# A change to a kernel

A Trainium2 kernel in raw Bass. Each change is traced through the code before it is run; then its result is given, and at the end why.

## The inputs

From the reference program:

~~~python
D_MODEL = 2048
BATCH = 1
SEQ = 256
DEPTH = 1
DEC_BATCH = 8
DEC_SEQ = 4
PAST_LEN = 1024
PAGE_SIZE = 128
MIX_WIDTH = D_MODEL
A_WIDTH = MIX_WIDTH // 2
A_GROUPS = 8
A_CH = A_WIDTH // A_GROUPS
A_CHUNK = 128
B_WIDTH = MIX_WIDTH - A_WIDTH
B_HEADS = 8
B_HEAD_DIM = B_WIDTH // B_HEADS
B_KV_HEADS = 2
B_GQA = B_HEADS // B_KV_HEADS
IDX_HEADS = 16
IDX_DIM = 64
TOPK_MAX = 256
Q_BLOCK = 128
REL_BUCKETS = 32
REL_MAX_DIST = 128
MEM_LEN = 256
MEM_HEADS = 4
MEM_HEAD_DIM = 128
MEM_WIDTH = MEM_HEADS * MEM_HEAD_DIM
N_GROUPS = 4
EXPERTS_PER_GROUP = 4
N_EXPERTS = N_GROUPS * EXPERTS_PER_GROUP
TOP_K_IN_GROUP = 2
EXPERT_FF = 512
EPS = 1e-6
IN_SIZES = (A_WIDTH, A_WIDTH, B_HEADS * B_HEAD_DIM, B_KV_HEADS * B_HEAD_DIM, B_KV_HEADS * B_HEAD_DIM, IDX_HEADS * IDX_DIM, IDX_DIM, IDX_HEADS)
IN_COLS = 2 * A_WIDTH + B_HEADS * B_HEAD_DIM + 2 * B_KV_HEADS * B_HEAD_DIM + IDX_HEADS * IDX_DIM + IDX_DIM + IDX_HEADS
kernel_name = 'hymba_gmlp_dsa_hmoe_decode_step'
~~~

The reference program's inputs, by name, type and shape:

~~~text
x_prompt: float32 [1, 256, 2048]
x_sample: float32 [8, 4, 2048]
cache_k: float32 [1, 80, 128, 2, 128]
cache_v: float32 [1, 80, 128, 2, 128]
cache_idx_k: float32 [1, 80, 128, 64]
cache_mem_k: float32 [1, 8, 256, 4, 128]
cache_mem_v: float32 [1, 8, 256, 4, 128]
page_table: int32 [8, 8]
mem_prompt: float32 [1, 256, 2048]
norm_mix: float32 [1, 2048]
w_in: float32 [1, 2048, 4688]
a_vnorm: float32 [1, 8, 128]
a_ws: float32 [1, 8, 128, 128]
a_b: float32 [1, 8, 128]
b_qnorm: float32 [1, 128]
b_knorm: float32 [1, 128]
rel_bias: float32 [32, 8]
w_out: float32 [1, 2048, 2048]
norm_mem: float32 [1, 2048]
mem_wq: float32 [1, 2048, 512]
mem_wk: float32 [1, 2048, 512]
mem_wv: float32 [1, 2048, 512]
mem_qnorm: float32 [1, 128]
mem_knorm: float32 [1, 128]
mem_wo: float32 [1, 512, 2048]
norm_ffn: float32 [1, 2048]
w_group: float32 [1, 2048, 4]
b_group: float32 [1, 4]
w_router: float32 [1, 2048, 16]
b_router: float32 [1, 16]
w_gate: float32 [1, 16, 2048, 512]
w_up: float32 [1, 16, 2048, 512]
w_down: float32 [1, 16, 512, 2048]
~~~

## The kernel

This version passes the check below. Parts that the changes do not touch are left out, as marked.

~~~python
import numpy as np
import concourse.bass as bass
from concourse import mybir
from contextlib import ExitStack
F32 = mybir.dt.float32
I32 = mybir.dt.int32
U32 = mybir.dt.uint32
ALU = mybir.AluOpType
ACT = mybir.ActivationFunctionType
AX = mybir.AxisListType
D = 2048
T = 256
NB, NS = 8, 4
R = NB * NS
# ... lines 15 to 17 left out
PAST, PAGE = 1024, 128
NPAGE = PAST // PAGE
NKEY = PAST + NS
# ... lines 21 to 26 left out
BIG = 1.0e30
TAKEN = -3.0e38
SCALE = 128.0 ** -0.5
ROWS = (128, 128, R)
# ... lines 31 to 33 left out
for _name, _w in (("ident", 128), ("tril", 128), ("rank", 128), ("ones", 128), ("causal", 128),
                  ("blk", 128), ("pick", 256), ("wmask", 256), ("newmask", 64), ("newcausal", 4),
                  ("relmask", 32), ("tok", 3), ("sub", 1), ("page", 8), ("iota_e", 16), ("iota_b", 8), ("fold", 32), ("iota_r", 64), ("half", 1)):
# ... lines 37 to 40 left out
BUCKET_COLS = NKEY + 384
# ... lines 42 to 46 left out
def shape_constants():
# ... lines 48 to 52 left out
    put("ident", (p == f).astype(np.float32))
# ... lines 54 to 56 left out
    put("causal", np.where(f <= p, 0, -BIG).astype(np.float32))
    put("blk", ((p // 4 == f // 4) & (f % 4 <= p % 4)).astype(np.float32))
    r, b, h, q = np.ogrid[0:32, 0:8, 0:8, 0:4]
    put("pick", ((r == b * 4 + q) & (h >= 0)).astype(np.float32).reshape(32, 256))
# ... lines 61 to 65 left out
    put("newcausal", np.where(s <= r % 4, 0, -BIG).astype(np.float32))
# ... lines 67 to 75 left out
    put("half", (p >= 64).astype(np.float32))
    put("fold", (p % 32 == np.arange(32)[None, :]).astype(np.float32))
    bk = np.zeros((128, BUCKET_COLS), np.float32)
    for qq in range(4):
        bu = t5_bucket(PAST + qq - np.arange(NKEY))
        bk[qq * 32 + bu, np.arange(NKEY)] = 1
    bu = t5_bucket(255 - np.arange(384))
    bk[bu, NKEY + np.arange(384)] = 1
    return c, bk
def decode_step(nc, consts, buckets, x_prompt, x_sample, cache_k, cache_v, cache_idx_k, cache_mem_k,
# ... lines 86 to 90 left out
    with ctx:
# ... lines 92 to 100 left out
        ring = sb("ring", 6 * MSLOT)
        def slot(i):
            return ring[:, (i % NSLOT) * SLOT:(i % NSLOT + 1) * SLOT].rearrange("p (k n) -> p k n", k=4)
        cursor = [NSLOT * SLOT]
        def early(w):
            at = cursor[0]
            cursor[0] += w
# ... lines 108 to 117 stand in the diff
        QZ, gav, gavS, Wz, SBLK = early(512), early(1024), early(256), early(256), early(256)
        SBLKn = early(256)
        biasSm, TOEP = early(NKEY), early(384)
        qiTs = early(512).rearrange("p (b x) -> p b x", b=8)
        X = sb("X", 6144)
        hx = X[:, :].rearrange("p (t d) -> p t d", t=3)
        Kt = X[:, 0:2048]
        biasT = X[:, 2048:4096].rearrange("p (h k) -> p h k", h=8)
        workS = X[:, 4096:4096 + NKEY]
        workP = X[:, 5136:5136 + 512].rearrange("p (t k) -> p t k", t=2)
# ... lines 128 to 130 left out
        stageK = nT_[:, 0:4096]
# ... lines 132 to 136 left out
        XN = XNN[:, 0:4400]
# ... lines 138 to 140 left out
        PB = XN[:, 0:2 * NKEY].rearrange("p (b k) -> p b k", b=2)
        PTs = XN[:, 2 * NKEY:2 * NKEY + 2304].rearrange("p (b k) -> p b k", b=2)
# ... lines 143 to 151 left out
        vS = sb("vS", 256)
        kTs = sb("kTs", 64)
# ... lines 154 to 165 left out
        def cc(name, rows=128):
            at, w = CONST_COLS[name]
            return cst[0:rows, at:at + w]
        ident = cc("ident")
        PS = ctx.enter_context(nc.psum_tensor("PS", [128, 8, 512], F32))
# ... lines 171 to 173 left out
        def S(name):
            if name not in sems:
                sems[name] = ctx.enter_context(nc.semaphore(name))
            return sems[name]
# ... lines 178 to 186 left out
        ITEM_OF = {(k, c): n for n, (k, c, _) in enumerate(ITEMS)}
        NITEM = len(ITEMS)
        N_OUT, N_MQ = ITEM_OF["out", 0], ITEM_OF["mq", 0]
        GROUPS = {("in", 7): 3, ("in", 8): 3, ("in", 6): 2, ("in", 4): 3, ("in", 5): 3,
                  ("in", 0): 3, ("in", 1): 3, ("mk", 0): 2, ("mq", 0): 3}
        AFTER = {n: ([("item", n - 1)] if ITEMS[n - 1][:2] in GROUPS else []) for n in range(1, N_OUT)}
# ... lines 193 to 199 left out
        AFTER[N_OUT - 1] += [("item", N_OUT - 1)]
        INSIDE = {(4, 4 + u): [("pair", u)] for u in range(8)}
        INSIDE.update({(4, 12): [("new", 0)], (4, 13): [("keys", 0)], (4, 14): [("raw", 0)], (4, 15): [("keys", 1)]})
        AFTER[4].remove(("item", 3))
        INSIDE[5, 3] = [("item", 3)]
        for b in range(6):
            INSIDE[5, 4 + 2 * b] = [("weigh", b), ("raw", b + 1)]
            INSIDE[5, 5 + 2 * b] = [("keys", b + 2)]
# ... lines 208 to 210 left out
        STEP_GROUPS = dict(index_weights=1, spatial_weights=3, spatial=5, memory_rows=8, bias_tables=3,
                           pair=2, new=1, keys=1, raw=2, weigh=0, fold=1)
        def groups_through(step):
            count = 0
            for n in range(N_OUT):
                steps = [("fold", n - 1)] * (n - 1 in FOLDED)
                steps += [what for kt in range(KT) for what in INSIDE.get((n, kt), [])]
                for what in AFTER[n]:
                    steps += [("fold", N_OUT - 1), what] if what == ("item", N_OUT - 1) else [what]
                for what in steps:
                    if what[0] == "item":
                        count += GROUPS[ITEMS[what[1]][:2]]
                    else:
                        count += STEP_GROUPS[what if isinstance(what, str) else what[0]]
                    if what == step:
                        return count
            return count + 1
        UNITS = [(t, h, 128 * (t + 1)) for t in range(2) for h in range(8)]
        RELU = XN[:, 0:1024].rearrange("p (b k) -> p b k", b=2)
        RELS = XN[0:64, 2048:2048 + 2 * PAST].rearrange("p (b k) -> p b k", b=2)
        RELN = small[0:64, 320:352]
        wiS = small[0:R, 0:64]
# ... lines 233 to 237 left out
        sq_sums = small[:, 200:212].rearrange("p (t c) -> p t c", t=3)
        PN = sb("PN", 64)
        relR, relX = relS[:, 0:8], relS[:, 8:40]
        abS = abP[:, 8:10]
        memX = stageM.rearrange("p (t d) -> p t d", t=2)
        idxP = stageM.rearrange("p (b r x) -> p b r x", b=8, r=4)
        kiTc = Kt[:, 0:1024].rearrange("p (b k) -> p b k", b=2)
# ... lines 245 to 254 stand in the diff
        mvv = mv[:, :].rearrange("p (t c) -> p t c", t=2)
        mkTv = mkT[:, :].rearrange("p (h k) -> p h k", h=4)
        mqTv = mqT[:, :].rearrange("p (h t) -> p h t", h=4)
        SQv = SQ[:, :].rearrange("p (u k) -> p u k", u=4)
        PTU = XN[:, 3584:4096].rearrange("p (u c k) -> p u c k", u=2, c=2)
        def mem_keys(b):
            at = b % 5
            x = XN[:, 1024 * at:1024 * at + 1024] if at < 2 else nT_[:, 4 * NT + 1024 * (at - 2):4 * NT + 1024 * (at - 1)]
            return x.rearrange("p (h k) -> p h k", h=4)
        def mem_values(b):
            at = b % 6
            x = C_[:, 1024 * at:1024 * at + 1024] if at < 2 else stageM[:, 1024 * (at - 2):1024 * (at - 1)]
# ... lines 267 to 269 left out
        kmg = stageM.rearrange("p (b r c) -> p b r c", b=4, r=2)
        KEYCUT = ((0, 512), (512, 1024), (1024, NKEY))
        AXX = AX.X
# ... lines 273 to 314 left out
        before = [r(16) for _ in range(2)]
# ... lines 316 to 330 left out
        def item_out(eng, n):
            if n in FOLDED:
                eng.wait_ge(S("misc_free"), groups_through(("fold", n)))
# ... lines 334 to 338 left out
        def _(sp):
            for t in range(2):
                sp.dma_start(hx[:, t, :], x_prompt[0, t * 128:(t + 1) * 128, :]).then_inc(S(f"x_in{t}"), 16)
            sp.dma_start(hx[0:R, 2, :], x_sample.rearrange("b s d -> (b s) d")).then_inc(S("x_in2"), 16)
            n = 0
            for kind, c, wv in ITEMS + [("wo", c, wo_v[:, :, c * 512:(c + 1) * 512]) for c in range(4)]:
                for q in range(4 if kind != "wo" else 1):
                    if n >= NSLOT:
                        sp.wait_ge(S("ring_free"), n - NSLOT + 1)
# ... lines 348 to 354 left out
            for e in range(NEXP):
                for i, (wv, part) in enumerate(LOTS):
# ... lines 357 to 366 left out
            with sp.Fori(0, NOVF) as b:
                with sp.If(b < nov):
                    e = sp.value_load(ids[0:1, bass.ds(b + 91, 1)], min_val=0, max_val=NEXP - 1)
                    for i, (wv, part) in enumerate(LOTS):
                        sp.wait_ge(S("moe_free"), b * NL + (NLOT + NRING - NL + i + 1))
                        sp.dma_start(ring_at[i], lot_of(wv, e, part)).then_inc(S(f"moe_in{i}"), 16)
            for s in range(NCOMB):
# ... lines 374 to 376 left out
                rows = hx[0:ROWS[t], t, :]
                if t < 2:
                    out, rows = (ap.rearrange("p (h x c) -> p h x c", h=2, x=2)[:, :, x, :] for ap in (out, rows))
                sp.dma_start(out, rows).then_inc(S("y_stored"), 16)
            sp.wait_ge(S("y_stored"), 16 * NCOMB)
        @block.gpsimd
        def _(pool):
            pool.wait_ge(S("gidx_ready"), 1)
            pool.wait_ge(S("misc_ready"), groups_through("memory_rows"))
            ik = cache_idx_k[0].rearrange("n (i r) d -> (n i) (r d)", r=8)
            ck = cache_k[0].rearrange("n (i r) c d -> (n i) (r c d)", r=8)
            cv = cache_v[0].rearrange("n (i r) c d -> (n i) (r c d)", r=8)
            def gather(out, table, b, done):
                nc.gpsimd.indirect_dma_start(out, None, table, bass.IndirectOffsetOnAxis(ap=gidx[:, b:b + 1], axis=0))\
                    .then_inc(S(done), 16)
            for b in range(8):
# ... lines 393 to 419 stand in the diff
                pool.dma_start(kmg[:, b % 4, :, :].rearrange("p r c -> p (r c)"),
                               cache_mem_k[0, b].rearrange("(p r) h d -> p (r h d)", p=128)).then_inc(S(f"mk_in{b % 4}"), 16)
                if b < 2:
                    pool.wait_ge(S("ring_free"), 4 * (N_OUT + 4))
                    load_mem_values(b)
            for b in range(2, 8):
                if b < 6:
                    pool.wait_ge(S("kt_ready"), 40 + 2 * (b + 3))
# ... lines 428 to 451 left out
        def _(pe):
            mm, tr = nc.tensor.matmul, nc.tensor.transpose
# ... lines 454 to 456 left out
            def transpose_rows(stage, src):
                for t in range(3):
                    pe.wait_ge(S("xnorm"), 3 * stage + t + 1)
                    for q in range(4):
# ... lines 461 to 463 left out
                        for i in range(4):
                            last = tr(PS[:, g % 4, 128 * i:128 * i + ROWS[t]],
                                      src(t)[0:ROWS[t], 4 * q + i:D:KT],
                                      ident[0:ROWS[t], 0:ROWS[t]])
                        last.then_inc(S("tr_ready"), 1)
            def strips(lhs, q, n, ws, width, st, sp_):
                for k in range(4):
                    last = mm(acc(n, 2)[32 * k:32 * k + 32, 0:width], lhs[:, 4 * q + k, T:NT], ws[:, k, 0:width],
                              start=st, stop=sp_)
                return last
            def products(n):
                kind, c, wv = ITEMS[n]
                width = wv.shape[2]
                lhs = {"in": nT, "mk": memT, "mv": memT, "out": mixT, "mq": nT}[kind]
                if 2 <= n < N_OUT:
# ... lines 479 to 481 left out
                if n >= N_OUT + 2 and kind == "out":
                    pe.wait_ge(S("h_add"), n - N_OUT - 1)
                for q in range(4):
                    m = ring_n[0]
                    pe.wait_ge(S(f"ring_in{m % NSLOT}"), 16 * (m // NSLOT + 1))
                    for k in range(4):
                        kt = 4 * q + k
                        if n == 0:
                            last = mm(acc(0, 0)[0:width, 0:NT], slot(m)[:, k, 0:width], nT[:, kt, :],
                                      start=kt == 0, stop=kt == KT - 1)
                            continue
                        for t in range(2):
                            last = mm(acc(n, t)[:, 0:width], lhs[:, kt, t * 128:(t + 1) * 128], slot(m)[:, k, 0:width],
                                      start=kt == 0, stop=kt == KT - 1)
                        if k < 3:
                            for what, i in INSIDE.get((n, kt), []):
                                inside[what](i)
                    if lhs is not memT and n:
                        last = strips(lhs, q, n, slot(m), width, q == 0, q == 3)
                    last.then_inc(S("ring_free"), 1)
                    ring_n[0] += 1
                    if q == 0 and n < N_OUT and n - 1 in FOLDED:
                        fold(n - 1)
                    for what, i in INSIDE.get((n, 4 * q + 3), []):
# ... lines 506 to 519 left out
            def group():
                n = misc[0]
                misc[0] += 1
                if n >= 2:
                    pe.wait_ge(S("misc_free"), n - 1)
# ... lines 525 to 553 left out
            def index_pair(i):
                if i == 0:
                    pe.wait_ge(S("misc_free"), misc[0] - 1)
# ... lines 557 to 559 left out
                for j in range(2):
                    for odd in range(2):
                        rows = slice(64 * odd, 64 * odd + 64)
# ... lines 563 to 579 left out
            def index_raw(b):
                pe.wait_ge(S("misc_free"), groups_through(("keys", b)))
                banks = (group(), group())
                for odd in range(2):
                    rows = slice(64 * odd, 64 * odd + 64)
                    done(mm(banks[odd][0:64, :], qiTs[rows, b, :], kiTc[rows, b % 2, :], start=True, stop=True))
            def index_weigh(b):
# ... lines 587 to 589 left out
                pe.wait_ge(S("misc_free"), groups_through(("raw", b)))
# ... lines 591 to 595 left out
            def spatial_weights():
# ... lines 597 to 604 left out
                for c in range(2):
                    last = tr(bank[:, c * 128:c * 128 + 128], SBLKn[:, c * 128:c * 128 + 128], ident)
                done(last)
            def spatial():
                item_normed(pe, ITEM_OF["in", 3])
                pe.wait_ge(S("misc_free"), misc[0])
                for pair in range(4):
                    bank = group()
                    for i in range(2):
                        g = 2 * pair + i
                        last = mm(bank[:, i * 256:i * 256 + 256], wsT[:, g, :], vn[:, :, g * 128:g * 128 + 128],
# ... lines 616 to 618 left out
                for c in range(2):
                    last = mm(bank[:, c * 128:c * 128 + 128], SBLK[:, c * 128:c * 128 + 128], vnS[:, c, :],
                              start=True, stop=True)
                done(last)
            def memory_rows():
                for t in range(2):
                    pe.wait_ge(S(f"mem_in{t}"), 16)
                    for q in range(4):
                        bank = group()
                        for i in range(4):
                            last = tr(bank[:, 128 * i:128 * i + 128], memX[:, t, 4 * q + i:D:KT], ident)
                        done(last)
            def bias_tables():
# ... lines 632 to 634 left out
                mm(bank[0:8, 0:384], relR[0:32, :], bkt[0:32, NKEY:NKEY + 384], start=True, stop=True)
                done(mm(bank[0:R, 384:388], relX, bkt[:, 1024:NKEY], start=True, stop=True))
                for i in range(2):
                    done(mm(group()[0:R, :], relX, bkt[:, 512 * i:512 * i + 512], start=True, stop=True))
            pe.wait_ge(S("ident_in"), 16)
            transpose_rows(0, lambda t: hx[:, t, :])
            pe.wait_ge(S("tr_free"), 12)
            steps = dict(index_weights=index_weights, spatial_weights=spatial_weights, spatial=spatial, memory_rows=memory_rows, bias_tables=bias_tables)
            for n in range(N_OUT):
# ... lines 644 to 646 left out
                for what in AFTER[n]:
                    if what == ("item", N_OUT - 1):
                        fold(N_OUT - 1)
                    if isinstance(what, str):
                        steps[what]()
                    else:
                        inside[what[0]](what[1])
            def unit_attention(base, units, scores, out):
                for u in range(len(units) + 4):
# ... lines 656 to 660 left out
                    if 0 <= v < len(units):
# ... lines 662 to 665 left out
                        for c in range(nk // 128):
                            last = tr(PS[:, 2 + v % 2, c * 128:c * 128 + 128],
                                      SQv[:, v % 4, c * 128:c * 128 + 128], ident)
                        last.then_inc(S("unit_pt"), 1)
                    v = u - 4
                    if 0 <= v < len(units):
# ... lines 672 to 675 left out
                        for c in range(nk // 128):
                            last = mm(PS[:, 4 + v % 2, 0:128], out(v, c), PTU[:, v % 2, c, :],
                                      start=c == 0, stop=c == nk // 128 - 1)
                        last.then_inc(S("unit_o"), 1)
            pe.wait_ge(S("misc_free"), misc[0])
            pe.wait_ge(S("acc_out"), N_OUT)
            def own_scores(u, bank):
                t, h, nk = UNITS[u]
                return mm(bank[:, 0:nk], qT[:, h, t * 128:t * 128 + 128], kT[:, h // 4, 0:nk], start=True, stop=True)
            unit_attention(0, UNITS, own_scores,
                           lambda v, c: vP[:, c, UNITS[v][1] // 4 * 128:UNITS[v][1] // 4 * 128 + 128])
            pe.wait_ge(S("unit_o_free"), len(UNITS))
            groups = [0]
            def kgroup():
                g = groups[0]
                groups[0] += 1
# ... lines 692 to 721 stand in the diff
                    bank = kgroup()
# ... lines 723 to 742 stand in the diff
                for c in range(2):
                    last = tr(bank[:, 128 * c:128 * c + 128], SQ[:, 256 * x + 128 * c:256 * x + 128 * c + 128], ident)
                last.then_inc(S("kt_ready"), 1)
            pe.wait_ge(S("kt_free"), groups[0])
            pe.nop().then_inc(S("moe_free"), 3)
            for n in range(N_OUT, N_MQ):
                products(n)
# ... lines 750 to 753 left out
            pe.wait_ge(S("misc_free"), misc[0])
            def mem_key_transposes(b):
                pe.wait_ge(S(f"mk_in{b % 4}"), 16 * (b // 4 + 1))
                for r in range(2):
                    bank = kgroup()
                    for h in range(4):
                        last = tr(bank[:, h * 128:h * 128 + 128], kmg[:, b % 4, r, h * 128:h * 128 + 128], ident)
                    last.then_inc(S("kt_ready"), 1)
            for b in range(4):
                mem_key_transposes(b)
            pe.wait_ge(S("kt_free"), groups[0])
            item_transposes(N_MQ)
            pe.wait_ge(S("misc_free"), misc[0])
            def mem_scores(u, bank):
                t, h, _ = UNITS_M[u]
                return mm(bank[:, 0:256], mqTv[:, h, t * 128:t * 128 + 128], mkTv[:, h, :], start=True, stop=True)
# ... lines 770 to 772 left out
            for b in range(8):
                if b >= 4:
                    mem_key_transposes(b)
                    pe.wait_ge(S("kt_free"), groups[0])
                for h in range(4):
                    last = mm(PS[32 * (b // 2):32 * (b // 2) + 32, 0, 0:256], MQZv[:, b, h, :], mem_keys(b)[:, h, :],
# ... lines 779 to 781 left out
            bank = kgroup()
            for r in range(2):
                last = tr(bank[:, r * 128:r * 128 + 128], PBm[:, r * 128:r * 128 + 128], ident)
            last.then_inc(S("kt_ready"), 1)
            pe.wait_ge(S("kt_free"), groups[0])
            for b in range(8):
                pe.wait_ge(S(f"mv_in{b % 6}"), 16 * (b // 6 + 1))
                rows = 32 * (b // 2)
                for r in range(2):
                    last = mm(PS[rows:rows + 32, 1 + b % 2, :], PTm[:, r, rows:rows + 32], mem_values(b)[:, r, :],
# ... lines 792 to 795 left out
            for z in range(2):
                bank = kgroup()
                for h in range(4):
                    last = tr(bank[:, 128 * h:128 * h + 128], SQ[:, 512 * z + 128 * h:512 * z + 128 * h + 128], ident)
                last.then_inc(S("kt_ready"), 1)
            pe.wait_ge(S("kt_free"), groups[0])
            for c in range(4):
# ... lines 803 to 806 left out
                for kt in range(4):
                    for t in range(2):
                        mm(acc(n, t), moT[:, kt, t * 128:t * 128 + 128], slot(m)[:, kt, :], start=kt == 0, stop=kt == 3)
                last = strips(moT, 0, n, slot(m), 512, True, True)
                last.then_inc(S("ring_free"), 1)
# ... lines 812 to 819 left out
            for kt in range(KT):
                j = 32 * (kt % 4)
                last = mm(PS[j:j + 32, 6, 0:NT], routeW[:, 32 * kt:32 * kt + 32], nT[:, kt, :], start=kt < 4, stop=kt >= KT - 4)
# ... lines 823 to 825 left out
            for t in range(3):
                last = mm(PS[0:ROWS[t], 4, 20 * t:20 * t + 20], logitT[:, t * 128:t * 128 + ROWS[t]], cc("fold")[:, 0:20],
# ... lines 828 to 830 left out
            for t in range(4):
                rows = ROWS[t] if t < 3 else 128
                for u in range(min(t + 1, 3)):
                    lhs = cc("rank" if u == t else "ones", ROWS[u])[:, 0:rows]
# ... lines 835 to 838 left out
            for n in range(6):
                rows = ROWS[n % 3]
# ... lines 841 to 849 left out
            def combine(k, s, banks):
                for half in range(2):
                    rows = slice(64 * half, 64 * half + 64)
# ... lines 853 to 867 left out
            def combine_over(b, s):
# ... lines 869 to 871 left out
                for half in range(2):
                    rows = slice(64 * half, 64 * half + 64)
# ... lines 874 to 944 left out
        def _(act):
# ... lines 946 to 948 left out
            act.dma_start(ident, consts[:, 0:128]).then_inc(S("ident_in"), 16)
# ... lines 950 to 968 left out
            def take():
                n = misc[0]
                misc[0] += 1
                act.wait_ge(S("misc_ready"), n + 1)
                return PS[:, 6 + n % 2, :]
            def gave(last):
                last.then_inc(S("misc_free"), 1)
            def evacuate(n):
                kind, c, _ = ITEMS[n]
                b, ps = n % 2, 3 * (n % 2)
                act.wait_ge(S("ring_free"), 4 * (n + 1))
# ... lines 980 to 999 left out
            def folded(n):
# ... lines 1001 to 1003 left out
                if c == 9:
                    rows = bank[:, 0:160].rearrange("p (t c) -> p t c", t=2)
# ... lines 1006 to 1017 left out
            def item_layout(n):
# ... lines 1019 to 1023 left out
                rows = {"mk": lambda: mkTv, "mq": lambda: mqTv,
# ... lines 1025 to 1040 left out
                elif c in (7, 8):
                    for half in range(2):
                        for to in range(2):
                            x = qiTs[64 * to:64 * to + 64, :, 32 * half + 16 * (c - 7):32 * half + 16 * (c - 7) + 16]
                            last = A(x.rearrange("p b (j q) -> p j b q", j=4), strip[64 * half:64 * half + 64], ACT.Copy)
                    gave(last)
                elif c in (4, 5):
                    kv = c - 4
                    gave(A(QZv[:, :, kv, 16 * kv:16 * kv + 16].rearrange("p b (j q) -> p j b q", j=4), strip, ACT.Copy))
                else:
                    gave(A(mixT[:, 4 * c:4 * c + 4, T:NT], bank[:, 0:128].rearrange("p (j k) -> p j k", j=4), ACT.Copy))
            def index_weights():
                gave(A(wiM, take()[0:64, 0:R], ACT.Copy))
            def index_pair(i):
                nk = 128 * (i // 4 + 1)
                for u in (2 * i, 2 * i + 1):
                    if u >= 2:
                        act.wait_ge(S("idxp_free"), u - 1)
                    bank = take()
                    gave(A(RELU[:, u % 2, :].rearrange("p (h k) -> p h k", h=2)[:, :, 0:nk],
                           bank.rearrange("p (h k) -> p h k", h=2)[:, :, 0:nk], ACT.Relu))
            def index_new(_):
                gave(A(RELN, take()[0:64, 0:8 * NS], ACT.Relu))
            def index_keys(b):
                gave(A(kiTc[:, b % 2, :], take(), ACT.Copy))
            def index_raw(b):
                if b >= 2:
                    act.wait_ge(S("idx_sum"), b - 1)
                for odd in range(2):
                    gave(A(RELS[:, b % 2, 0:PAST].rearrange("p (x r z) -> p r x z", r=4, z=2)[:, :, :, odd],
                           take()[0:64, :].rearrange("p (r x) -> p r x", r=4), ACT.Relu))
# ... lines 1072 to 1075 left out
            inside = dict(pair=index_pair, new=index_new, keys=index_keys, raw=index_raw, weigh=lambda b: None, item=item_done)
            def spatial_weights():
                for half in range(2):
                    gave(A(wsT[:, 4 * half:4 * half + 4, :], take().rearrange("p (g t) -> p g t", g=4), ACT.Copy))
                gave(A(SBLK, take()[:, 0:256], ACT.Copy))
            def spatial():
# ... lines 1082 to 1085 left out
                for pair in range(4):
                    bank = take()
                    for i in range(2):
                        g = 2 * pair + i
                        last = A(vn[:, :, g * 128:g * 128 + 128], bank[:, i * 256:i * 256 + 256].rearrange("p (t c) -> p t c", t=2),
                                 ACT.Identity, bias=abP[:, g:g + 1])
                    gave(last)
                bank = take()
                for c in range(2):
                    last = A(vnS[:, c, :], bank[:, c * 128:c * 128 + 128], ACT.Identity, bias=abS[:, c:c + 1])
                gave(last)
            def store_item(n):
# ... lines 1098 to 1102 left out
                pairs = {("in", 9): lambda: [(o_ki[0, 0].rearrange("(t p) d -> p t d", p=128), nat[:, b, :, 0:64]),
                                             (o_kis[0].rearrange("b s d -> (b s) d"), natS[0:R, b * 128:b * 128 + 64])],
                         ("in", 6): lambda: [(o_k[0, 0].rearrange("(t p) h d -> p t (h d)", p=128), nat[:, b, :, 0:256]),
                                             (o_v[0, 0].rearrange("(t p) h d -> p t (h d)", p=128), vP),
                                             (o_vs[0].rearrange("b s h d -> (b s) (h d)"), vS[0:R, :])] +
# ... lines 1108 to 1116 left out
            def vn_rows(c):
                rows = o_cvs[0].rearrange("b s g d -> (b s) g d")
                return [(rows[:, 4 * c + j, :], vnS[32 * j:32 * j + 32, c, :]) for j in range(4)]
# ... lines 1120 to 1122 left out
            act.dma_start(ids[:, 16:80], bass.AP(page_table.tensor, 0, [[0, 128], [1, NB * NPAGE]])).then_inc(S("pt_in"), 16)
            act.dma_start(bkt, buckets).then_inc(S("bkt_in"), 16)
            def memory_rows():
                for g in range(8):
                    t, q = g // 4, g % 4
                    gave(A(memT[:, 4 * q:4 * q + 4, t * 128:t * 128 + 128], take().rearrange("p (k t) -> p k t", k=4), ACT.Copy))
            def bias_tables():
                bank = take()
# ... lines 1131 to 1137 stand in the diff
            act.dma_start(gav[:, :], bass.AP(a_vnorm.tensor, 0, [[0, 128], [1, 1024]])).then_inc(S("gh_in"), 16)
            for j in range(4):
                act.dma_start(gavS[32 * j:32 * j + 32, :].rearrange("p (c d) -> p c d", c=2),
                              bass.AP(a_vnorm.tensor, 128 * j, [[0, 32], [512, 2], [1, 128]])).then_inc(S("gh_in"), 16)
            for c in range(2):
                for j in range(4):
                    act.dma_start(abS[32 * j:32 * j + 32, c:c + 1],
# ... lines 1145 to 1149 left out
            for n in range(N_OUT):
                if n - 1 in FOLDED:
                    folded(n - 1)
                for kt in range(KT):
                    for what, i in INSIDE.get((n, kt), []):
                        inside[what](i)
                evacuate(n)
                for what in AFTER[n]:
                    if what == ("item", N_OUT - 1):
                        folded(N_OUT - 1)
                    if isinstance(what, str):
                        steps[what]()
                    else:
                        inside[what[0]](what[1])
# ... lines 1164 to 1174 left out
            def unit_attention(base, units, dest):
                for u in range(len(units) + 4):
# ... lines 1177 to 1185 left out
                        if v >= 2:
                            act.wait_ge(S("unit_o"), base + v - 1)
                        A(PTU[:, v % 2, 0:nk // 128, :], PS[:, 2 + v % 2, 0:nk].rearrange("p (c k) -> p c k", k=128),
                          ACT.Copy).then_inc(S("unit_pt_free"), 1)
                    v = u - 4
                    if 0 <= v < len(units):
                        act.wait_ge(S("unit_o"), base + v + 1)
# ... lines 1193 to 1206 stand in the diff
                        .then_inc(S("s_exp"), 1)
            act.wait_ge(S("s_max"), 2)
            A(PB[:, 1, :], PSF[:, 1536:1536 + NKEY], ACT.Exp, bias=st_neg[:, 1:2], accum_out=st_sum[:, 1:2])\
                .then_inc(S("s_exp"), 1)
            g = 32
            for x in range(2):
                for part in range(3):
                    act.wait_ge(S("kt_ready"), g + 1)
                    if part < 2:
                        A(PTs[:, x, part * 512:part * 512 + 512], PS[:, 6 + g % 2, :], ACT.Copy).then_inc(S("kt_free"), 1)
                    else:
                        A(PTs[0:R, x, 1024:1152], PS[0:R, 6 + g % 2, 0:128], ACT.Copy).then_inc(S("kt_free"), 1)
                    g += 1
            for x in range(2):
                act.wait_ge(S("s_o"), 4 * (x + 1))
                A(SQ[:, 256 * x:256 * x + 256], PS[:, x, 0:256], ACT.Copy).then_inc(S("s_o_sb"), 1)
            for x in range(2):
                act.wait_ge(S("kt_ready"), g + 1)
# ... lines 1225 to 1228 left out
                last.then_inc(S("kt_free"), 1)
# ... lines 1230 to 1234 left out
            def lay_mem_keys(b, g):
                for r in range(2):
                    act.wait_ge(S("kt_ready"), g + r + 1)
                    if b >= 5 and r == 0:
                        act.wait_ge(S("m_qk"), b - 4)
                    A(mem_keys(b)[:, :, r * 128:r * 128 + 128], PS[:, 6 + (g + r) % 2, :].rearrange("p (h x) -> p h x", h=4),
                      ACT.Copy).then_inc(S("kt_free"), 1)
# ... lines 1242 to 1258 left out
            act.wait_ge(S("kt_ready"), g + 1)
            A(PTm, PS[:, 6 + g % 2, 0:256].rearrange("p (r x) -> p r x", r=2), ACT.Copy).then_inc(S("kt_free"), 1)
# ... lines 1261 to 1263 left out
            for z in range(2):
                act.wait_ge(S("kt_ready"), g + 1)
# ... lines 1266 to 1269 left out
                last.then_inc(S("kt_free"), 1)
# ... lines 1271 to 1293 left out
        def _(dve):
            V = nc.vector
            own = Chain(dve, "dve_step")
            V.memset(small[:, 200:212], 0.0).then_inc(S("sums_zero"), 1)
            TT, TS, STT = V.tensor_tensor, V.tensor_scalar, V.scalar_tensor_tensor
# ... lines 1299 to 1306 left out
            def norm_rows(stage):
                def norm(t):
# ... lines 1309 to 1313 left out
                    TS(out, hx[0:n, t, :], xrs[0:n, t:t + 1], None, ALU.mult).then_inc(S("xnorm"), 1)
# ... lines 1315 to 1341 left out
            def groups(ap):
# ... lines 1343 to 1345 left out
            def norm_item(n):
# ... lines 1347 to 1364 left out
                elif c in (2, 3):
# ... lines 1366 to 1369 left out
                    own(V.tensor_reduce(gsum[:, 0:8], sq, AXX, ALU.add))
                    rsqrt(grs[:, 0:8], gx[:, 0:8], gsum[:, 0:8], 1.0 / 128, gt[:, 0:8])
                    own(TT(x, x, bc(grs[:, 0:8], 2, [128, 8, 128]), ALU.mult))
                    own(TT(vn[:, :, cc_ * 512:cc_ * 512 + 512], nat[:, b, :, :],
# ... lines 1374 to 1376 left out
                else:
                    dve.wait_ge(S("misc_free"), groups_through("spatial"))
                    own(TT(nat[:, b, :, :], nat[:, b, :, :], vn[:, :, c * 512:c * 512 + 512], ALU.mult))
                    TT(row, row, vnS[:, c, :], ALU.mult).then_inc(S("normed"), 1)
            def top_rounds(work, best, rounds):
                for _ in range(rounds):
                    own(V.max(best, work))
                    own(V.match_replace(work, best, work, TAKEN))
# ... lines 1385 to 1389 left out
            own(TT(pages, ids[:, 16:80].rearrange("p (b j) -> p b j", b=8), bc(cc("page"), 1, [128, 8, 8]), ALU.mult))
            own(V.tensor_reduce(gsum[:, 0:8], pages, AXX, ALU.add))
            TS(gidx, gsum[:, 0:8], 16.0, cc("sub"), ALU.mult, ALU.add).then_inc(S("gidx_ready"), 1)
            dve.wait_ge(S("rel_in"), 16)
            TT(relX.rearrange("p (h q) -> p h q", h=8), bc(relR, 2, [128, 8, 4]),
               cc("relmask").rearrange("p (h q) -> p h q", h=8), ALU.mult).then_inc(S("rel_ready"), 1)
            dve.wait_ge(S("gh_in"), 16 * 9)
            own(TS(gh[:, 0:128], gh[:, 0:128], SCALE, None, ALU.mult))
            own(TS(gh[:, 256:384], gh[:, 256:384], SCALE, None, ALU.mult))
            dve.wait_ge(S("ws_in"), 16 * 17)
            for c in range(2):
                last = TT(SBLKn[:, c * 128:c * 128 + 128].rearrange("p (x t) -> p x t", t=4),
                          bc(wsS[:, 4 * c:4 * c + 4], 1, [128, 32, 4]), cc("blk").rearrange("p (x t) -> p x t", t=4), ALU.mult)
            last.then_inc(S("sblk_ready"), 1)
            dve.wait_ge(S("misc_free"), groups_through("index_weights"))
            TT(Wz[0:64, :].rearrange("p (b r) -> p b r", b=8), bc(wiM, 1, [64, 8, 32]),
               cc("wmask", 64).rearrange("p (b r) -> p b r", b=8), ALU.mult).then_inc(S("wz_ready"), 1)
            own(V.tensor_copy(workP[:, 0, 0:128], cc("causal")))
            own(V.memset(workP[:, 1, 0:128], 0.0))
            own(V.tensor_copy(workP[:, 1, 128:256], cc("causal")))
            for u in range(16):
                t, nk = u // 8, 128 * (u // 8 + 1)
                dve.wait_ge(S("misc_free"), groups_through(("pair", u // 2)) - 1 + u % 2)
                for hh in range(2):
                    h = 4 * (u % 8 // 2) + 2 * hh + u % 2
                    last = STT(workP[:, t, 0:nk], RELU[:, u % 2, hh * 256:hh * 256 + nk], wiP[:, t * 16 + h:t * 16 + h + 1],
                               workP[:, t, 0:nk], ALU.mult, ALU.add)
# ... lines 1417 to 1422 left out
            bestS = top8[0:R, 8:16]
            for t in range(2):
                nk = 128 * (t + 1)
                top_rounds(workP[:, t, 0:nk], best, TOPK_P // 8)
                own(TS(workP[:, t, 0:nk], workP[:, t, 0:nk], TAKEN, -BIG, ALU.not_equal, ALU.mult))
                own(TT(workP[:, t, nk - 128:nk], workP[:, t, nk - 128:nk], cc("causal"), ALU.add))
# ... lines 1429 to 1431 left out
            own(V.tensor_copy(workS[0:R, 0:PAST], PSF[0:R, 0:PAST]))
            TT(workS[0:R, PAST:NKEY], PSF[0:R, PAST:NKEY], cc("newcausal", R), ALU.add).then_inc(S("scoreS"), 1)
            dve.wait_ge(S("scoreS"), 1)
            rounds = TOPK_S // 8
            def some_rounds(k):
                nonlocal rounds
                k = min(k, rounds)
                top_rounds(workS[0:R, :], bestS, k)
                rounds -= k
            for n in range(5, N_OUT):
                if ITEMS[n][0] != "mv":
                    norm_item(n)
                if n == 8:
                    dve.wait_ge(S("wsn_in"), 16)
# ... lines 1446 to 1453 stand in the diff
                        nk = units[u][2]
                        dve.wait_ge(S("unit_s"), base + u + 1)
                        if u >= 4:
                            dve.wait_ge(S("unit_pt"), base + u - 3)
                        buf, m = SQv[:, u % 4, 0:nk], masks(u)
                        if m:
                            TT(buf, PS[:, u % 2, 0:nk], m[0], ALU.add).then_inc(S("unit_added"), 1)
                            dve.wait_ge(S("unit_added"), base + u + 1)
                            own(TT(buf, buf, m[1], ALU.add))
# ... lines 1463 to 1467 left out
                    if v >= 0:
# ... lines 1469 to 1471 left out
                        TS(SQv[:, v % 4, 0:nk], SQv[:, v % 4, 0:nk], st_inv[:, v % 4:v % 4 + 1], None, ALU.mult)\
# ... lines 1473 to 1478 left out
            def sample_softmax(x):
                dve.wait_ge(S("s_logits"), x + 1)
                V.tensor_reduce(st_neg[:, x:x + 1], PSF[:, 1536 * x:1536 * x + NKEY], AXX, ALU.max, negate=True).then_inc(S("s_max"), 1)
                dve.wait_ge(S("s_exp"), x + 1)
                own(V.reciprocal(st_inv[:, x:x + 1], st_sum[:, x:x + 1]))
                own(TS(PB[:, x, :], PB[:, x, :], st_inv[:, x:x + 1], None, ALU.mult))
                TT(PN[:, x * 32:x * 32 + 32].rearrange("p (b s) -> p b s", b=8), bc(PB[:, x, PAST:NKEY], 1, [128, 8, 4]),
                   cc("newmask")[:, x * 32:x * 32 + 32].rearrange("p (b s) -> p b s", b=8), ALU.mult).then_inc(S("s_probs"), 1)
            sample_softmax(0)
            sample_softmax(1)
            def add_chunk(c, n, total):
                dve.wait_ge(S("ring_free"), total)
                ps = 3 * (n % 2)
                cols = slice(512 * c, 512 * c + 512)
                TT(hx[:, 0:2, cols], hx[:, 0:2, cols], PS[:, ps:ps + 2, :], ALU.add)
                for k in range(4):
                    last = TT(hx[0:R, 2, cols], hx[0:R, 2, cols], PS[32 * k:32 * k + 32, ps + 2, :], ALU.add)
# ... lines 1496 to 1498 left out
            dve.wait_ge(S("h_in"), 48)
            for c in range(4):
                add_chunk(c, N_OUT + c, 4 * (N_OUT + c + 1))
# ... lines 1502 to 1511 left out
            TS(PBm, PBm, st_inv[:, 0:1], None, ALU.mult).then_inc(S("m_probs"), 1)
# ... lines 1513 to 1518 left out
            own(TT(LG[:, 0:2, :], PS[:, 4, 0:40].rearrange("p (t n) -> p t n", t=2), bc(routeB, 1, [128, 2, 20]), ALU.add))
            own(TT(LG[0:R, 2, :], PS[0:R, 4, 40:60], routeB[0:R, :], ALU.add))
            m3 = r_max.unsqueeze(2).broadcast_to([128, 3, 4])
            desc = bc(r_desc, 1, [128, 3, 4])
            own(TS(r_desc, cc("iota_e")[:, 0:4], -1.0, 4.0, ALU.mult, ALU.add))
            def softmax(i, x):
# ... lines 1525 to 1527 left out
                own(V.tensor_reduce(r_sum, RX[i], AXX, ALU.add))
# ... lines 1529 to 1554 left out
            TT(AS, AA[0], AA[1], ALU.add).then_inc(S("picked"), 1)
# ... lines 1556 to 1601 left out
            TS(tabS[:, :], PS[:, 7, 0:NBLK], 2.0, cc("half"), ALU.mult, ALU.add).then_inc(S("tab_ready"), 1)
# ... lines 1603 to 1678 left out
~~~

## The check

Each version is built for the chip and then run in the instruction-level simulator with its race detector on. The run must end, and the outputs must be finite and agree with the reference within bounds. A version can fail by a data race, a semaphore race, a deadlock, NaN or inf, wrong values, a read of memory that it has not written, or a refusal by the build. The simulator fills memory that was never written with NaN and refuses most reads of bytes that still belong to an earlier tile.

## Change 1, to the kernel above

~~~diff
--- before.py
+++ after.py
@@ -108,10 +108,13 @@
             assert cursor[0] <= 6 * MSLOT
             return ring[:, at:at + w]
         stageM = early(4096)
-        vn = early(2048).rearrange("p (t c) -> p t c", t=2)
+        vn_ = early(2048)
+        vn = vn_.rearrange("p (t c) -> p t c", t=2)
         vnS = early(256).rearrange("p (c d) -> p c d", c=2)
-        qT = early(2048).rearrange("p (h t) -> p h t", h=8)
-        qiT = early(2048).rearrange("p (h t) -> p h t", h=8)
+        qT_ = early(2048)
+        qT = qT_.rearrange("p (h t) -> p h t", h=8)
+        qiT_ = early(2048)
+        qiT = qiT_.rearrange("p (h t) -> p h t", h=8)
         kT = early(512).rearrange("p (h t) -> p h t", h=2)
         vP = early(512).rearrange("p (t c) -> p t c", t=2)
         kiT = early(NT)
@@ -245,10 +248,15 @@
         wsN = Kt[:, 0:1024].rearrange("p (g s) -> p g s", g=8)
         wsT = Kt[:, 1024:2048].rearrange("p (g s) -> p g s", g=8)
         gidx = ids[:, 0:8]
-        kg = stageK.rearrange("p (b r c d) -> p b r c d", b=2, r=8, c=2)
+        def staged(b):
+            return (stageM, stageK)[b % 4 // 2][:, 2048 * (b % 2):2048 * (b % 2) + 2048]
+        def keys_raw(b):
+            return staged(b).rearrange("p (r c d) -> p r c d", r=8, c=2)
         def values(b):
-            return (stageM, stageK)[b % 4 // 2][:, 2048 * (b % 2):2048 * (b % 2) + 2048]
-        KtH = Kt.rearrange("p (c k) -> p c k", c=2)
+            return staged(b) if b < 4 else (vn_, qT_, qiT_, Kt)[b - 4]
+        def keys_t(b):
+            return (Kt, X[:, 2048:4096], qT_, qiT_)[b % 4].rearrange("p (c k) -> p c k", c=2)
+        maskS = PB[0:R, 1, :]
         QZv = QZ[:, :].rearrange("p (b c x) -> p b c x", b=8, c=2)
         MQZv = MQZ[:, :].rearrange("p (b h x) -> p b h x", b=8, h=4)
         PSF = PS[:, :, :].rearrange("p b n -> p (b n)")
@@ -393,27 +401,28 @@
                 gather(stageM[:, 512 * b:512 * b + 512], ik, b, "idx_in")
             pool.wait_ge(S("misc_ready"), groups_through(("raw", 7)))
             pool.dma_start(wsN, a_ws[0].rearrange("g t s -> t g s")).then_inc(S("wsn_in"), 16)
-            pool.wait_ge(S("ring_free"), 4 * N_OUT)
-            for b in range(8):
-                if b >= 2:
-                    pool.wait_ge(S("kt_ready"), 4 * (b - 1))
-                gather(stageK[:, 2048 * (b % 2):2048 * (b % 2) + 2048], ck, b, f"k_in{b % 2}")
-                if b < 2:
-                    gather(values(b), cv, b, f"v_in{b}")
-            for b in (2, 3):
-                pool.wait_ge(S("kt_ready"), 4 * (b + 5))
+            for b in range(12):
+                if b == 2:
+                    pool.wait_ge(S("ring_free"), 4 * N_OUT)
+                if b >= 4:
+                    pool.wait_ge(S("kt_ready"), 4 * (b - 3))
+                if b < 8:
+                    gather(staged(b), ck, b, f"k_in{b % 4}")
+                else:
+                    gather(values(b - 8), cv, b - 8, f"v_in{b - 8}")
+            pool.wait_ge(S("misc_free"), groups_through(("item", N_OUT - 1)))
+            gather(values(4), cv, 4, "v_in4")
+            pool.wait_ge(S("s_qk"), 2)
+            for b in (5, 6, 7):
                 gather(values(b), cv, b, f"v_in{b}")
             pool.wait_ge(S("s_logits"), 2)
-            for t in range(2):
-                pool.dma_start(hx[:, t, :], x_prompt[0, t * 128:(t + 1) * 128, :]).then_inc(S("h_in"), 16)
+            pool.dma_start(hx[:, 1, :], x_prompt[0, 128:256, :]).then_inc(S("h_in"), 16)
             pool.dma_start(hx[0:R, 2, :], x_sample.rearrange("b s d -> (b s) d")).then_inc(S("h_in"), 16)
-            for b in range(4, 8):
-                pool.wait_ge(S("s_o"), b - 3)
-                gather(values(b), cv, b, f"v_in{b % 4}")
+            pool.wait_ge(S("s_o"), 8)
+            pool.dma_start(hx[:, 0, :], x_prompt[0, 0:128, :]).then_inc(S("h_in"), 16)
             def load_mem_values(b):
                 pool.dma_start(mem_values(b).rearrange("p r c -> p (r c)"),
                                cache_mem_v[0, b].rearrange("(p r) h d -> p (r h d)", p=128)).then_inc(S(f"mv_in{b % 6}"), 16)
-            pool.wait_ge(S("s_o"), 8)
             for b in range(8):
                 if b >= 4:
                     pool.wait_ge(S("kt_ready"), 40 + 2 * (b - 3))
@@ -692,30 +701,33 @@
                 if g >= 2:
                     pe.wait_ge(S("kt_free"), g - 1)
                 return PS[:, 6 + g % 2, :]
-            pe.wait_ge(S("topkS"), 1)
-            for b in range(8):
-                pe.wait_ge(S(f"k_in{b % 2}"), 16 * (b // 2 + 1))
-                for c in range(2):
-                    for half in range(2):
-                        bank = kgroup()
-                        for i in range(4):
-                            last = tr(bank[:, i * 128:i * 128 + 128], kg[:, b % 2, 4 * half + i, c, :], ident)
-                        last.then_inc(S("kt_ready"), 1)
-                pe.wait_ge(S("kt_free"), 4 * (b + 1))
-                rows = slice(32 * (b % 4), 32 * (b % 4) + 32)
-                for c in range(2):
+            for x in range(2):
+                four = range(4 * x, 4 * x + 4)
+                for b in four:
+                    pe.wait_ge(S(f"k_in{b % 4}"), 16 * (x + 1))
+                    for c in range(2):
+                        for half in range(2):
+                            bank = kgroup()
+                            for i in range(4):
+                                last = tr(bank[:, i * 128:i * 128 + 128], keys_raw(b)[:, 4 * half + i, c, :], ident)
+                            last.then_inc(S("kt_ready"), 1)
+                pe.wait_ge(S("kt_free"), groups[0])
+                for i, (a, z) in enumerate(KEYCUT):
+                    for c in range(2):
+                        for b in four:
+                            keys = keys_t(b)[:, c, a:z] if i < 2 else kTs[:, c * 32 + 4 * b:c * 32 + 4 * b + 4]
+                            last = mm(PS[32 * (b % 4):32 * (b % 4) + 32, 3 * x + i, 0:z - a], QZv[:, b, c, :], keys,
+                                      start=c == 0, stop=False)
+                last.then_inc(S("s_qk"), 1)
+                if x == 0:
+                    pe.wait_ge(S("topkS"), 1)
+                for what in range(2):
                     for i, (a, z) in enumerate(KEYCUT):
-                        keys = KtH[:, c, a:z] if i < 2 else kTs[:, c * 32 + 4 * b:c * 32 + 4 * b + 4]
-                        last = mm(PS[rows, 3 * (b // 4) + i, 0:z - a], QZv[:, b, c, :], keys, start=c == 0, stop=False)
-                last.then_inc(S("s_qk"), 1)
-                if b % 4 == 3:
-                    for what in range(2):
-                        for i, (a, z) in enumerate(KEYCUT):
-                            for d in range(b - 3, b + 1):
-                                lhs = (cc("ident", R)[:, 0:R], cc("pick", R)[:, 32 * d:32 * d + 32])[what]
-                                last = mm(PS[32 * (d % 4):32 * (d % 4) + 32, 3 * (b // 4) + i, 0:z - a], lhs,
-                                          (biasSm[0:R, a:z], workS[0:R, a:z])[what], start=False, stop=what == 1)
-                    last.then_inc(S("s_logits"), 1)
+                        for d in four:
+                            lhs = (cc("ident", R)[:, 0:R], cc("pick", R)[:, 32 * d:32 * d + 32])[what]
+                            last = mm(PS[32 * (d % 4):32 * (d % 4) + 32, 3 * x + i, 0:z - a], lhs,
+                                      (biasSm[0:R, a:z], maskS[:, a:z])[what], start=False, stop=what == 1)
+                last.then_inc(S("s_logits"), 1)
             for x in range(2):
                 pe.wait_ge(S("s_probs"), x + 1)
                 for g in range(3):
@@ -723,20 +735,20 @@
                     if g < 2:
                         for i in range(4):
                             r = 4 * g + i
-                            last = tr(bank[:, i * 128:i * 128 + 128], PB[:, x, r:PAST:8], ident)
+                            last = tr(bank[:, i * 128:i * 128 + 128], PB[:, x, 128 * r:128 * r + 128], ident)
                     else:
                         last = tr(bank[0:R, 0:128], PN[:, x * 32:x * 32 + 32], ident)
                     last.then_inc(S("kt_ready"), 1)
                 pe.wait_ge(S("kt_free"), groups[0])
                 for b in range(4 * x, 4 * x + 4):
-                    pe.wait_ge(S(f"v_in{b % 4}"), 16 * (b // 4 + 1))
-                    rows = 32 * (b % 4)
-                    out = PS[rows:rows + 32, x, 0:256]
-                    for r in range(8):
-                        mm(out, PTs[:, x, r * 128 + rows:r * 128 + rows + 32], values(b)[:, 256 * r:256 * r + 256],
-                           start=r == 0, stop=False)
-                    mm(out, PTs[0:R, x, 1024 + rows:1024 + rows + 32], vS[0:R, :], start=False, stop=True)\
-                        .then_inc(S("s_o"), 1)
+                    pe.wait_ge(S(f"v_in{b}"), 16)
+                for r in range(9):
+                    for b in range(4):
+                        rows = 32 * b
+                        probs, v = (PTs[:, x, r * 128 + rows:r * 128 + rows + 32], values(4 * x + b)[:, 256 * r:256 * r + 256]) \
+                            if r < 8 else (PTs[0:R, x, 1024 + rows:1024 + rows + 32], vS[0:R, :])
+                        last = mm(PS[rows:rows + 32, x, 0:256], probs, v, start=r == 0, stop=r == 8)
+                last.then_inc(S("s_o"), 4)
             for x in range(2):
                 pe.wait_ge(S("s_o_sb"), x + 1)
                 bank = kgroup()
@@ -1131,7 +1143,8 @@
                 own(A(TOEP[0:8, :], bank[0:8, 0:384], ACT.Copy))
                 A(biasSm[0:R, 1024:NKEY], bank[0:R, 384:388], ACT.Copy).then_inc(S("misc_free"), 1)
                 for i in range(2):
-                    gave(A(biasSm[0:R, 512 * i:512 * i + 512], take()[0:R, :], ACT.Copy))
+                    gave(A(biasSm[0:R, 0:PAST].rearrange("p (r x) -> p x r", r=8)[:, 64 * i:64 * i + 64, :],
+                           take()[0:R, :].rearrange("p (x r) -> p x r", r=8), ACT.Copy))
                 act.dma_start(toep[:, :, 0:384], bc(TOEP[0:8, :], 1, [8, 128, 384])).then_inc(S("toep_out"), 16)
             for i, g in enumerate((b_qnorm, b_knorm, mem_qnorm, mem_knorm)):
                 act.dma_start(gh[:, 128 * i:128 * i + 128], bass.AP(g.tensor, 0, [[0, 128], [1, 128]])).then_inc(S("gh_in"), 16)
@@ -1193,14 +1206,13 @@
                         A(dest(v), PS[:, 4 + v % 2, 0:128], ACT.Copy).then_inc(S("unit_o_free"), 1)
             unit_attention(0, UNITS, lambda v: mixT[:, 8 + UNITS[v][1], UNITS[v][0] * 128:UNITS[v][0] * 128 + 128])
             for b in range(8):
-                if b:
-                    act.wait_ge(S("s_qk"), b)
+                if b == 4:
+                    act.wait_ge(S("s_qk"), 1)
                 for c in range(2):
                     for half in range(2):
                         g = 4 * b + 2 * c + half
                         act.wait_ge(S("kt_ready"), g + 1)
-                        keys = KtH[:, c, :].rearrange("p (x r) -> p r x", r=8)[:, 4 * half:4 * half + 4, :]
-                        A(keys, PS[:, 6 + g % 2, :].rearrange("p (r x) -> p r x", r=4), ACT.Copy).then_inc(S("kt_free"), 1)
+                        A(keys_t(b)[:, c, 512 * half:512 * half + 512], PS[:, 6 + g % 2, :], ACT.Copy).then_inc(S("kt_free"), 1)
                 if b == 5:
                     act.wait_ge(S("s_max"), 1)
                     A(PB[:, 0, :], PSF[:, 0:NKEY], ACT.Exp, bias=st_neg[:, 0:1], accum_out=st_sum[:, 0:1])\
@@ -1446,8 +1458,10 @@
                     TT(wsN, wsN, bc(cc("tril"), 1, [128, 8, 128]), ALU.mult).then_inc(S("ws_masked"), 1)
                 some_rounds(TOPK_STEP)
             some_rounds(rounds)
-            own(TS(workS[0:R, :], workS[0:R, :], TAKEN, -BIG, ALU.not_equal, ALU.mult))
-            TT(workS[0:R, PAST:NKEY], workS[0:R, PAST:NKEY], cc("newcausal", R), ALU.add).then_inc(S("topkS"), 1)
+            own(TS(maskS[:, 0:PAST].rearrange("p (r x) -> p x r", r=8),
+                   workS[0:R, 0:PAST].rearrange("p (x r) -> p x r", r=8), TAKEN, -BIG, ALU.not_equal, ALU.mult))
+            own(TS(maskS[:, PAST:NKEY], workS[0:R, PAST:NKEY], TAKEN, -BIG, ALU.not_equal, ALU.mult))
+            TT(maskS[:, PAST:NKEY], maskS[:, PAST:NKEY], cc("newcausal", R), ALU.add).then_inc(S("topkS"), 1)
             def unit_attention(base, units, masks):
                 for u in range(len(units) + 1):
                     if u < len(units):
~~~

### Trace

1. Hunks in order.
 - Names `vn_`, `qT_`, `qiT_` for the flat slices; sizes and `early` order unchanged.
 - `kg`/`KtH` go. `staged`, `keys_raw`, a new `values`, `keys_t` and `maskS` (XN columns 1028:2056, 32 rows) arrive.
 - Pool: twelve gathers into four stages, `k_in0..3`, `v_in0..7`, moved `h_in` loads.
 - PE: QK over four batches at once, `s_qk` twice instead of eight times, mask from `maskS`; probabilities in 128-column blocks, PV loop turned round, `s_o` by 4.
 - ACT: `biasSm` permuted; key copies contiguous; wait `s_qk` 1 at b == 4.
 - DVE: mask written permuted into `maskS`.

2. Key order. A gathered row p holds keys 8p+r. The transpose of `keys_raw(b)[:, 4*half+i, c, :]` gives 128 columns x for r = 4*half+i. ACT puts bank column 128i+x at 512*half+128i+x, which is r*128+x. `biasSm` bank i holds natural keys 512i..512i+511, read as (x r) with 64 x, and written to "(r x)" at x = 64i..64i+63. `maskS` reads natural (x r) and writes (r x). All three agree. PV takes `PB[:, x, 128*r:128*r+128]`, transposed to partition x, against `values[:, 256*r...]`, which is row p, key 8p+r. The four new keys stay at 1024:1028. Order is consistent.

3. Stage slots. `staged`: b=0 stageM 0:2048, 1 stageM 2048:4096, 2 stageK 0:2048, 3 stageK 2048:4096. Do b=0,1, gathered before the `ring_free` wait, hit live stageM? The index rows sit there, read by the `keys` transposes. INSIDE places the last, keys 7, at (5,15); pool waited for `misc_ready` through raw 7, whose ACT input is the copy of keys 7, so PE is past those reads. `memX` was read before `memory_rows` ended. stageK is nT; b=2 waits `ring_free` 4*N_OUT, the last read of nT by those items. Closed.

4. Reuse in the loop. b=4 waits `kt_ready` 4, all four groups of batch 0, then overwrites stage 0. b=8 waits 20 (batch 4 transposed) and puts values(0) there. b=11 waits 32. `k_in0` gets its second 16 only after PE passed the first, so two DMAs never share it in flight; PE waits 16 then 32. Each `v_in` gets one DMA.

5. Keys before QK. `keys_t` for 0..3: Kt, X[2048:4096], `qT_`, `qiT_`. X[2048:4096] is `biasT`; is DVE still reading it in the units? ACT finishes its own `unit_attention`, whose last copy waits `unit_o` for unit 16; PE's output follows DVE's normalised probabilities, so DVE's additions are done. `qT_` is last read by `own_scores`, on PE before that same output. `qiT_` was read in the index pairs, earlier on PE. Kt held `wsT`, read in `spatial`. Each write also waits `kt_ready`, from a PE transpose behind the units.

6. Second four. ACT at b=4 waits `s_qk` 1, attached to the last matmul of x=0's key products; matmuls complete in program order, so Kt and the rest are free through b=7. The dropped waits `s_qk` 1..3 guarded a single Kt that is now four buffers. Nothing else printed waits for an `s_qk` larger than 2.

7. Progress. PE x=0: needs `k_in0..3`, then `kt_free` 16, which ACT gives without waiting on `s_qk`. `topkS` comes in DVE's order before its unit attention, so it has been raised already. PE then raises `s_logits` 1, DVE `s_max` 1, which ACT awaits at b=5. PE x=1 needs k gathers 4..7, awaiting `kt_ready` 4..16, all raised in x=0. Pool then needs 20..32, `misc_free` (already waited for by PE before the units), `s_qk` 2, `s_logits` 2. PE x=0 PV needs `v_in0..3`, gathered in the loop; x=1 needs `v_in4..7`. Pool's `s_o` 8 comes after every gather. No cycle.

8. Late values. values(4) is `vn_`: the last readers are spatial and the DVE products for the "in" columns 0 and 1, whose transposes precede the last item's `misc_free`. values(5), (6), (7) are `qT_`, `qiT_`, Kt, holding keys 6, 7, 4 until `s_qk` 2, which pool awaits. `hx[:, 1]` lies over keys 5, `hx[0:R, 2]` over `workS`; both come after `s_logits` 2. `hx[:, 0]` is Kt, that is values(7), and waits `s_o` 8. Three increments still make `h_in` 48.

9. Does MoE weight loading run over `qT_`/`vn_`, now alive longer? They are in the ring. The printed release is `pe.nop().then_inc(S("moe_free"), 3)`, after a `kt_free` wait on transposes that follow PV. SP's first waits are left out, but QZ, `biasSm` and stageM in the same ring area were already used in this phase.

10. `maskS`. It is written at XN 1028:2056. RELU is 0:1024, RELS 2048:4096, PTU 3584:4096; none meet it. PB[:, 0] ends at 1028, so ACT's exp for x=0 does not touch it while x=1 still needs it. The exp into PB[:, 1] waits `s_max` 2, behind `s_logits` 2, behind PE's last mask read. Lines 233 to 237 may place other scratch in XN; unseen. DVE chains both TS through `own` before the TT, and `topkS` orders PE.

11. PSUM. QK for c=0 starts four batches in four quadrants of one bank, then c=1 adds. The Trainium skill on PSUM says groups in different quadrants of one bank are independent, so a start clears only its own quadrant. PV's r-outer order has the same form, starting at r=0 and stopping at r=8. Banks 0..2 were freed by `unit_o_free` 16; x=0's PV in bank 0 and x=1's in bank 1 follow `s_probs`, after exp read banks 0..2. ACT reads bank 0 at `s_o` 4 while PE writes bank 1: separate banks.

12. Operands. `maskS` and `pick` both start at partition 0 with 32 rows. Permuted views are three dims, one row per partition step. An increment of 4 on a matmul: the Trainium skill gives 1 as the compute increment, while the printed `moe_free` nop uses 3; a small build risk. ACT waits 4*(x+1), matching 4 and 8. `kt_ready` still totals 32+6+2 = 40 as later waits need.

13. The riskiest access is ACT's write of keys 1 over `biasT`, closed by `act.wait_ge(S("unit_o"), base + v + 1)`; next is `maskS`, limited by unseen scratch. No fault follows from the printed lines; the version is expected to pass.

Verdict before the run: it passes the check (chance of passing: 85 in 100).

### Result

The version passed the check. It also gave the right result on a Trainium2 chip.

## Why change 1 passed

A near version failed with a semaphore race:

~~~text
SemaphoreRace: PE (I-2227) waits for semaphore $135 v_in0 >= 16, which can be met by Pool (I-540) (incremented it to 16) and also by Pool (I-556) (incremented it to 32): on hardware the wait may pass after either.
~~~

From that version to this one:

~~~diff
--- before.py
+++ after.py
@@ -410,10 +410,10 @@
                     gather(staged(b), ck, b, f"k_in{b % 4}")
                 else:
-                    gather(values(b - 8), cv, b - 8, f"v_in{b % 4}")
+                    gather(values(b - 8), cv, b - 8, f"v_in{b - 8}")
             pool.wait_ge(S("misc_free"), groups_through(("item", N_OUT - 1)))
-            gather(values(4), cv, 4, "v_in0")
+            gather(values(4), cv, 4, "v_in4")
             pool.wait_ge(S("s_qk"), 2)
             for b in (5, 6, 7):
-                gather(values(b), cv, b, f"v_in{b % 4}")
+                gather(values(b), cv, b, f"v_in{b}")
             pool.wait_ge(S("s_logits"), 2)
             pool.dma_start(hx[:, 1, :], x_prompt[0, 128:256, :]).then_inc(S("h_in"), 16)
@@ -741,6 +741,6 @@
                     last.then_inc(S("kt_ready"), 1)
                 pe.wait_ge(S("kt_free"), groups[0])
-                for b in range(4):
-                    pe.wait_ge(S(f"v_in{b}"), 16 * (x + 1))
+                for b in range(4 * x, 4 * x + 4):
+                    pe.wait_ge(S(f"v_in{b}"), 16)
                 for r in range(9):
                     for b in range(4):
~~~

The place where it could most easily have broken is the value semaphores. The old kernel reused four of them, and `pool.wait_ge(S("s_o"), b - 3)` put each second gather behind the PE work that had passed the first wait. The change removes that wait. values(4) now follows the loop's `kt_ready` waits, up to 32, which the PE raises before any `v_in` wait, and a `misc_free` wait that the PE passes before its units; values(5) to (7) follow `s_qk` 2, which precedes every `v_in` wait.

What keeps it right is one semaphore per gather: `f"v_in{b - 8}"` for values 0 to 3, `"v_in4"`, `f"v_in{b}"` for 5 to 7, and the PE's `pe.wait_ge(S(f"v_in{b}"), 16)`. Each receives exactly 16 once.

The near version used `f"v_in{b % 4}"` and `"v_in0"` again. In the message, Pool I-540 takes `v_in0` to 16 and I-556 takes it to 32, likely the gathers of values(0) and values(4), with the second ordered neither after the PE's wait for 16 nor after the first increment.

The rule is in the message. The Trainium skill's DMA page gives the reason: engines finish independently, so two transfers in flight can fill one count early, and it asks for one semaphore per in-flight slot. The `k_in` semaphores stay shared because `kt_ready` orders their reuse.

The trace in hindsight. The forecast was right. Step 4 decided it with "Each `v_in` gets one DMA"; it did not name the removed `s_o` wait that had ordered the old reuse.

Step 10 is false where it says "none meet it": RELS covers 2048:4096 and `maskS` 1028:2056, so columns 2048:2056 are shared. It is harmless: RELS is read by the weighing, whose scores DVE copies from `PSF` into `workS` long before it writes `maskS`.

Step 6 says "dropped waits `s_qk` 1..3"; ACT in the old code waited for 1 to 7, now only for 1.

Steps 9 and 10 leaned on left-out lines. The run settles those doubts, and step 12's doubt about an increment of 4.

To carry over. When a change removes a wait that stood between two DMAs on one semaphore, check whether the second increment is still ordered after the consumer's wait for the first, or after the first increment itself; if neither, a wait for the first alone can be met by either, and one semaphore for each DMA in flight, as here, cures it.
